# A change to a kernel

A Trainium2 kernel in raw Bass. Each change is traced through the code before it is run; then its result is given, and at the end why.

## The inputs

From the reference program:

~~~python
D_MODEL = 1024
BATCH = 1
SEQ = 512
DEPTH = 2
GRID_W = 64
CTX_LEN = 256
N_MIXERS = 2
HEAD_DIM = 64
N_Q_HEADS = D_MODEL // HEAD_DIM
N_KV_HEADS = N_Q_HEADS // 4
GQA_GROUP = N_Q_HEADS // N_KV_HEADS
Q_DIM = N_Q_HEADS * HEAD_DIM
KV_DIM = N_KV_HEADS * HEAD_DIM
WINDOW = 128
ATTN_BLOCK = 128
ROPE_THETA = 10000.0
ROPE_AXIS_DIM = HEAD_DIM // 2
CONV_WIDTH = 3
D_FF_DENSE = 2816
N_EXPERTS = 8
TOP_K = 2
D_FF_EXPERT = 3584
MOE_BLOCK = 128
LN_EPS = 1e-5
MASK_VALUE = -1e30
DEEPNORM_ALPHA = (2 * DEPTH) ** 0.25
DEEPNORM_BETA = (8 * DEPTH) ** -0.25
N_ATTN_LAYERS = (DEPTH + N_MIXERS - 1) // N_MIXERS
N_CONV_LAYERS = DEPTH // N_MIXERS
N_DENSE_LAYERS = (DEPTH + 1) // 2
N_MOE_LAYERS = DEPTH // 2
kernel_name = 'hybrid_window_gqa_shortconv_moe_dit'
_drawn_inputs = setup_inputs
def setup_inputs(seed: int = 0) -> dict:
    key = jax.random.key(seed)
    ks = jax.random.split(key, 22)
    D = D_MODEL
    def nrm(k, shape, scale):
        return jax.random.normal(k, shape, jnp.float32) * scale
    return {
        'x': nrm(ks[0], (BATCH, SEQ, D), 1.0),
        'c': nrm(ks[1], (BATCH, D), 1.0),
        'ctx': nrm(ks[2], (BATCH, CTX_LEN, D), 1.0),
        'c_ctx': nrm(ks[3], (D,), 1.0),
        'w_mod': nrm(ks[4], (DEPTH, D, 6 * D), 0.5 * D ** -0.5),
        'b_mod': nrm(ks[5], (DEPTH, 6 * D), 0.01),
        'ln_g': 1.0 + nrm(ks[6], (DEPTH, 2, D), 0.02),
        'ln_b': nrm(ks[7], (DEPTH, 2, D), 0.02),
        'attn_w_qkv': nrm(ks[8], (N_ATTN_LAYERS, D, Q_DIM + 2 * KV_DIM), D ** -0.5),
        'attn_w_o': nrm(ks[9], (N_ATTN_LAYERS, Q_DIM, D), Q_DIM ** -0.5 * DEEPNORM_BETA),
        'attn_sink': nrm(ks[10], (N_ATTN_LAYERS, N_Q_HEADS), 0.5),
        'conv_w_in': nrm(ks[11], (N_CONV_LAYERS, D, 3 * D), D ** -0.5),
        'conv_w': nrm(ks[12], (N_CONV_LAYERS, CONV_WIDTH, D), CONV_WIDTH ** -0.5),
        'conv_w_out': nrm(ks[13], (N_CONV_LAYERS, D, D), D ** -0.5 * DEEPNORM_BETA),
        'ffn_w1': nrm(ks[14], (N_DENSE_LAYERS, D, D_FF_DENSE), D ** -0.5),
        'ffn_w3': nrm(ks[15], (N_DENSE_LAYERS, D, D_FF_DENSE), D ** -0.5),
        'ffn_w2': nrm(ks[16], (N_DENSE_LAYERS, D_FF_DENSE, D), D_FF_DENSE ** -0.5 * DEEPNORM_BETA),
        'moe_router': nrm(ks[17], (N_MOE_LAYERS, D, N_EXPERTS), D ** -0.5),
        'moe_w1': nrm(ks[18], (N_MOE_LAYERS, N_EXPERTS, D, D_FF_EXPERT), D ** -0.5),
        'moe_w3': nrm(ks[19], (N_MOE_LAYERS, N_EXPERTS, D, D_FF_EXPERT), D ** -0.5),
        'moe_w2': nrm(ks[20], (N_MOE_LAYERS, N_EXPERTS, D_FF_EXPERT, D), D_FF_EXPERT ** -0.5 * DEEPNORM_BETA),
    }
def setup_inputs(seed=0):
    import zlib
    import numpy as np
    out = dict(_drawn_inputs(seed))
    spreads = {}
    factors = {'ctx': 6.689, 'c_ctx': 3.238, 'b_mod': 6.411, 'attn_sink': 64.0}
    for name, (base, spread) in spreads.items():
        noise = np.random.default_rng([zlib.crc32(name.encode()), seed]).standard_normal(out[name].shape)
        drawn = base * np.exp(spread * noise) if base else spread * noise
        out[name] = __import__('jax').numpy.asarray(drawn.astype(out[name].dtype))
    for name, factor in factors.items():
        out[name] = (out[name] * factor).astype(out[name].dtype)
    return out
~~~

## The kernel

This version passes the check below. Parts that the changes do not touch are left out, as marked.

~~~python
from contextlib import ExitStack, contextmanager
import concourse.bass as bass
from concourse import mybir
F32 = mybir.dt.float32
F32R = mybir.dt.float32r
I32 = mybir.dt.int32
U32 = mybir.dt.uint32
ALU = mybir.AluOpType
ACT = mybir.ActivationFunctionType
AX = mybir.AxisListType
P = 128
D = 1024
KD = D // P
T = 512
CTX = 256
HD = 64
NH = 16
NKV = 4
FF = 2816
NE = 8
FE = 3584
UNIT = 2048
BLK = 128
NBLK = T // BLK
WIN = 3 * BLK
NKEY = CTX + WIN
FF_PARTS = (8, 6, 8)
GROUPS = FE // 512
# ... lines 29 to 34 stand in the diff
MASKED = -1e30
DOWN6 = ([0, 1], [2, 3, 4], [5, 6, 7])
NPAIR = NBLK * NH // 2
# ... lines 38 to 44 left out
MOD_A = 8
MOD_E = 12
MOD_B = 4
# ... lines 48 to 57 left out
N_RC = 272
class Turns:
    def __init__(self):
        self.at, self.levels = {}, []
    def n(self, key):
        v = self.at.get(key, 0) + 1
        self.at[key] = v
        for i, per in self.levels:
            if per.get(key):
                v = i * per[key] + v
        return v
    def skip(self, key, k):
        self.at[key] = self.at.get(key, 0) + k
# ... lines 71 to 74 left out
    def loop(self, eng, count, per, start=0):
        before = dict(self.at)
        with eng.Fori(start, start + count) if isinstance(count, int) else eng.Fori(0, count) as i:
            self.levels.append((i - start if start else i, per))
            yield i
            self.levels.pop()
        for key in set(per) | set(self.at):
            did = self.at.get(key, 0) - before.get(key, 0)
            assert did == per.get(key, 0), (key, did, per.get(key, 0))
            if isinstance(count, int):
                self.at[key] = before.get(key, 0) + count * did
def program(nc, small, xT_in, ctxT_in, rope, maskin, rconst, lnrow, w_mod, w_pre, w_moe, out):
    with ExitStack() as ctx:
        def sem(name):
            return ctx.enter_context(nc.semaphore(name))
        base = 16512
        limit = 229344
        cur = [base]
        def put(name, shape, dt, at=None):
            size = 4
            for s in shape[1:]:
                size *= s
            off = cur[0] if at is None else at
            t = nc.alloc_sbuf_tensor_at(name, shape, dt, offset=off)
            if at is None:
                cur[0] += size
                assert cur[0] <= limit, (name, cur[0])
            else:
                assert at + size <= limit, (name, at + size)
            return t
        RAW = [put(f"raw{i}", [P, UNIT], F32) for i in range(4)]
# ... lines 106 to 109 left out
        o_xz = cur[0]
        XZ = put("xz", [P, KD, T], F32)
        o_ah = cur[0]
        AH = put("ah", [P, KD, T], F32R)
        o_al = cur[0]
        AL = put("al", [P, KD, T], F32R)
        SMALL = put("small", [P, N_SM], F32)
        MOD = put("mod", [P, 2, 2 * 48], F32)
# ... lines 118 to 123 stand in the diff
        LSUM = put("lsum", [P, NH], F32)
        ES = put("es", [P, NH], F32)
        RS = put("rs", [P, NH], F32)
        NSINK = put("nsink", [P, NH], F32)
        CWG = put("cwg", [P, 3, 2], F32)
        cur[0] = (cur[0] + 63) // 64 * 64
        r2 = cur[0]
        Q = put("q", [P, KD, T], F32, r2)
        CX = put("cx", [P, KD, CTX], F32, r2)
# ... lines 133 to 164 left out
        assert r2 + 47104 + 28672 <= limit and r2 + 45152 <= o
        HF = put("hf", [P, KD, T], F32, o_ah)
        HT = put("ht", [P, 4, D], F32, o_al)
        XTH = put("xth", [P, KD, CAP], F32R, o_xz)
        XTL = put("xtl", [P, KD, CAP], F32R, o_xz + 8192)
        XR = put("xr", [P, 4, D], F32, r2)
        RAW += [put(f"raw{i}", [P, UNIT], F32, r2 + 16384 + 8192 * (i - 4)) for i in (4, 5)]
        XG = put("xg", [P, 2, D], F32, r2 + 32768)
        HH = put("hh", [P, 2, CAP], F32R, r2 + 40960)
# ... lines 174 to 179 stand in the diff
        LOB = put("lob", [P, 2, KD, 256], F32R, o_al)
        HI5 = put("hi5", [P, UNIT], F32R, r2 + 49152)
        LO5 = put("lo5", [P, UNIT], F32R, r2 + 57344)
        RT = put("rt", [P, N_RC], F32, r2 + 45088)
        ZT = put("zt", [P, D], F32, r2 + 46176)
# ... lines 185 to 190 left out
        o = r2 + 65536
        LG = put("lg", [P, 4, NE], F32, o + 1088)
        MX = put("mx", [P, 4, 8], F32, o + 1216)
        IX = put("ix", [P, 4, 8], U32, o + 1344)
        IXF = put("ixf", [P, 4, 2], F32, o + 1472)
        OH = put("oh", [P, 2, 4, NE], F32, o + 1504)
        MM = put("mm", [P, 4, NE], F32, o + 1760)
        DD = put("dd", [P, 4, 4], F32, o + 1888)
# ... lines 199 to 213 stand in the diff
        YG = [[put(f"yg{i}{c}", [P, D], F32, base + 16384 + 8192 * i + 4096 * c) for c in range(2)] for i in range(2)]
        ZF = [put(f"zf{i}", [P, D], F32, base + 32768 + 4096 * i) for i in range(4)]
        BST = put("bst", [P, 2, 6], F32, base + 49152)
# ... lines 217 to 223 stand in the diff
        raw_used = [sem(f"raw_used{i}") for i in range(6)]
        hi_ready = [sem(f"hi_ready{i}") for i in range(6)]
        unit_done = [sem(f"unit_done{i}") for i in range(3)]
        pair_free = [sem(f"pair_free{i}") for i in range(3)]
        modw_in, pool_step, mod_sums = sem("w_mod_in"), sem("pool_step"), sem("mod_sums")
        mod_full, mrow_ready = sem("mod_full"), sem("mrow_ready")
        mod_free = sem("mod_free")
        silp_zero, sel_ready, alpha_done, cg_ready = map(sem, ("silp_zero", "sel_ready", "alpha_done", "cg_ready"))
        dve_step = sem("dve_step")
        silc_ready, idr_ready = sem("silc_ready"), sem("idr_ready")
        xz_ready, hf_ready = sem("xz_ready"), sem("hf_ready")
        tmp_ready, ah_ready, al_ready = map(sem, ("tmp_ready", "ah_ready", "al_ready"))
        ctx_tmp, cxh_ready, cxl_ready = map(sem, ("ctx_tmp", "cxh_ready", "cxl_ready"))
        kv_ready, rope_done = sem("kv_ready"), sem("rope_done")
        mid_done, s_full, nm_ready, pr_ready = sem("mid_scores_done"), sem("scores_full"), sem("max_ready"), sem("probs_ready")
        pt_full, pta_ready, ptd_ready, av_done = map(sem, ("pt_full", "pta_ready", "ptd_ready", "av_done"))
        sa_ready, es_ready, rs_ready, rb_full = map(sem, ("sink_arg_ready", "sink_exp_ready", "rsum_ready", "rsum_rows_full"))
        rrow_ready, nt_ready, oh_ready, ol_ready = map(sem, ("rsum_rows_ready", "attn_out_ready", "oh_ready", "ol_ready"))
        z_ready, sq_ready, stats_in, stats_full, m2_ready, var_ready, sd_ready = map(sem, (
            "z_ready", "sq_ready", "stats_in", "stats_full", "m2_ready", "var_ready", "sd_ready"))
        sg_ready, f_ready, fh_ready, fl_ready = map(sem, ("silu_ready", "f_ready", "fh_ready", "fl_ready"))
        cs_ready, yc_ready = sem("cs_ready"), sem("yc_ready")
        lg_full, mask_ready, pos_full, gate_in, gate_exp = map(sem, (
            "logits_full", "choice_ready", "pos_full", "gate_in", "gate_exp"))
        tr_full, tr_free = sem("rows_full"), sem("rows_free")
        dest_ready, routed = sem("dest_ready"), sem("routed")
        zero_ready, zeroed, scattered = sem("zero_ready"), sem("zeroed"), sem("scattered")
# ... lines 251 to 256 stand in the diff
        dg_ready, g2_full, g2_ready = sem("dg_ready"), sem("g2_full"), sem("g2_ready")
        yg_in = [sem(f"yg_in{i}") for i in range(2)]
        yg_free = sem("yg_free")
        z_part, n_ready, zg_ready, out_last = map(sem, ("z_part", "n_ready", "zg_ready", "out_last"))
        v_ready, sdf_ready, out_ready, out_done = map(sem, ("v_ready", "sdf_ready", "out_ready", "out_done"))
# ... lines 262 to 264 left out
        ident = sm("ident")
# ... lines 266 to 274 left out
        def raw8(s):
            return RAW[s][:].rearrange("p (k n) -> p k n", k=KD)
# ... lines 277 to 279 left out
        def ring_per(units):
            per = {}
            for r in SLOT[units]:
# ... lines 283 to 294 stand in the diff
        def times(per, n):
            return {k: v * n for k, v in per.items()}
        def window(b):
# ... lines 298 to 400 left out
        def attention_pe(pe):
# ... lines 402 to 404 left out
            def scores(s):
# ... lines 406 to 408 left out
                first, last = win[0] * BLK, (win[-1] + 1) * BLK
                def part(f, c, n, keys):
                    rows_ = slice(HD * f, HD * f + HD)
# ... lines 412 to 439 left out
            def row_sums(t):
                pe.wait_ge(rs_ready, t + 1)
                for q in range(2):
                    for f in range(2):
                        h = batch_cols(t).start + 2 * q + f
                        ins = pe.matmul(PSF[HD * f:HD * f + HD, ROWS_AT + q * BLK:ROWS_AT + (q + 1) * BLK],
                                        RS[:, h:h + 1].to_broadcast([P, HD]), ident, start=True, stop=True,
                                        skip_group_check=True, tile_position=(0, HD * f))
                return ins
            def turn(p, g):
# ... lines 450 to 455 left out
            def values(p, chunks):
                b, kp, n = p // 8, p % 8 // 4, n_keys(p)
                for c in chunks:
                    for f in range(2):
# ... lines 460 to 462 left out
                        ins = pe.matmul(PS[HD * f:HD * f + HD, 7, (p % 2) * BLK:(p % 2 + 1) * BLK], v,
                                        PTS[p % 2][:, n * f + c, :], start=(c == 0), stop=(c == n - 1),
                                        skip_group_check=True, tile_position=(0, HD * f))
# ... lines 466 to 500 left out
        def _(sp):
            t = Turns()
            sp.dma_start(SMALL[:], small).then_inc(small_in, 16)
            def load(slot, src):
                sp.wait_ge(raw_used[slot], t.n(("raw", slot)))
                sp.dma_start(RAW[slot][:], src).then_inc(raw_loaded[slot], 16)
# ... lines 507 to 516 left out
            sp.dma_start(SIN[:], rope[:, T:2 * T]).then_inc(rope_in, 16)
# ... lines 518 to 523 left out
            for name, count, units in SEGMENTS[2:]:
                per = {k: v for k, v in ring_per(units).items() if k[0] == "raw"}
                if count > 1:
                    with t.loop(sp, count, per) as i:
                        for j, r in enumerate(SLOT[units]):
                            load(r, w_pre[bass.ds(i * units + (u0 + j), 1), :, :].rearrange("o p n -> (o p) n"))
                else:
                    for j, r in enumerate(SLOT[units]):
                        load(r, w_pre[u0 + j])
                u0 += count * units
# ... lines 534 to 564 stand in the diff
            for i in range(4):
                sp.wait_ge(out_ready, i + 1) if i < 3 else sp.wait_ge(out_last, 1)
                sp.dma_start(outv[i], ZF[i][:]).then_inc(out_done, 16)
            sp.wait_ge(out_done, 64)
        @block.gpsimd
        def _(pool):
            pool.wait_ge(ol_ready, 4 * NBLK)
            pool.dma_start(RT[:], rconst).then_inc(rc_in, 16)
            pool.wait_ge(zero_ready, 1)
            with pool.Fori(0, N_ROWS // P) as a:
                pool.dma_start(xg_d[bass.ds(a * P, P), :], ZT[:]).then_inc(zeroed, 16)
            with pool.Fori(NE * CAP // P, N_ROWS // P) as a:
                pool.dma_start(yg_d[bass.ds(a * P, P), :], ZT[:]).then_inc(zeroed, 16)
            pool.wait_ge(zeroed, 16 * (N_ROWS + MAX_OVER * CAP) // P)
# ... lines 579 to 587 left out
            for u in range(n_units):
                n, slot = u // MOD_B, u % (2 * MOD_B)
# ... lines 590 to 594 left out
                pool.tensor_tensor(MT[:], w[:, 0:4], w[:, 4:8], ALU.add).then_inc(pool_step, 1)
# ... lines 596 to 598 left out
                pool.tensor_tensor(MT[:, 0:2], MT[:, 0:2], MT[:, 2:4], ALU.add).then_inc(pool_step, 1)
                pool.wait_ge(pool_step, u * 4 + 3)
                pool.tensor_tensor(MSB[:, slot:slot + 1, :], MT[:, 0:1, :], MT[:, 1:2, :], ALU.add).then_inc(pool_step, 1)
                pool.wait_ge(pool_step, u * 4 + 4)
                pool.sem_inc(mod_sums, 1)
            pool.sem_inc(raw_used[3], 1)
            pool.wait_ge(dest_ready, 1)
            pool.wait_ge(tr_free, 4)
            for c in range(2):
                for i in range(4):
                    pool.indirect_dma_start(xg_d[:, :], bass.IndirectOffsetOnAxis(ap=DI[:, c, i:i + 1], axis=0),
                                            HT[:, i, :], None).then_inc(scattered, 16)
            pool.wait_ge(scattered, 16 * 8)
# ... lines 612 to 623 stand in the diff
            with pool.Fori(0, NE - 1) as e:
# ... lines 625 to 644 stand in the diff
                pool.wait_ge(n_ready, i + 1)
                pool.tensor_tensor(ZF[i][:], ZF[i][:], LNR[:, 0, :], ALU.mult).then_inc(zg_ready, 1)
                pool.wait_ge(zg_ready, i + 1)
                pool.tensor_tensor(ZF[i][:], ZF[i][:], LNR[:, 1, :], ALU.add).then_inc(out_ready, 1)
        @block.scalar
        def _(act):
            t = Turns()
            def full_split(r, h):
                act.wait_ge(raw_loaded[r], t.n(("raw", r)) * 16)
                act.wait_ge(unit_done[h], t.n(("hs", h)))
                act.activation(HI[h][:], RAW[r][:], ACT.Copy).then_inc(hi_ready[h], 1)
            def done(h):
                act.wait_ge(unit_done[h], t.n(("ud", h)) + 1)
            for s in raw_used:
                act.sem_inc(s, 1)
            for s in unit_done:
                act.sem_inc(s, 1)
            for s in pair_free:
# ... lines 663 to 668 stand in the diff
            act.wait_ge(silp_zero, 1)
            act.activation(SILP[:, :, 0:2], sm("cc").rearrange("p (k v) -> p k v", v=2), ACT.Silu).then_inc(silc_ready, 1)
            act.activation(IDR[:], ident, ACT.Copy).then_inc(idr_ready, 1)
            def mod_row(p):
                act.wait_ge(raw_used[2 * (p % 2) + 1], 2 + p // 2)
                act.activation(MP[p][:], PS[:, p, :], ACT.Copy).then_inc(mrow_ready, 1)
# ... lines 675 to 680 left out
            def mod_part(e):
                act.wait_ge(raw_used[3], 4 + e)
                act.wait_ge(mod_full, 1)
                act.activation(MP[e][:], PS[:, 6, :], ACT.Copy).then_inc(mrow_ready, 1)
            cnt = {"tmp": 0}
# ... lines 686 to 720 left out
            for name, count, units in SEGMENTS:
# ... lines 722 to 784 left out
                if name == "co":
                    layer_norm(3)
                    for k in range(KD):
                        act.wait_ge(tmp_ready, cnt["tmp"] + k + 1)
                        act.activation(HF[:, k, :], XZ[:, k, :], ACT.Identity, bias=COEF[:, 3, 1, k:k + 1],
                                       scale=COEF[:, 3, 0, k:k + 1]).then_inc(hf_ready, 1)
                        act.wait_ge(hf_ready, k + 1)
                        scale_x(3, k)
            def high(j):
                r, h = WHERE[j]
                act.wait_ge(raw_loaded[r], t.n(("raw", r)) * 16)
                act.activation(HI_OF[j], raw8(r), ACT.Copy).then_inc(hi_ready[h], 1)
            act.wait_ge(unit_done[0], t.n(("hs", 0)))
            high(0)
            act.wait_ge(unit_done[1], t.n(("hs", 1)))
            high(1)
            act.wait_ge(gate_in, 1)
            act.activation(DD[:, 1, :], DD[:, 0, :], ACT.Exp).then_inc(gate_exp, 1)
            for i in range(8):
                act.wait_ge(tr_full, i + 1)
                dst = HT[:, i, :] if i < 4 else XR[:, i - 4, :]
                act.activation(dst.rearrange("p (b n) -> p b n", b=2), PS[:, 2 + 2 * (i % 2):4 + 2 * (i % 2), :],
                               ACT.Copy).then_inc(tr_free, 1)
            act.wait_ge(tr_free, 8)
            act.sem_inc(pair_free[1], 1)
            act.sem_inc(pair_free[2], 1)
            act.wait_ge(routed, 1)
            act.wait_ge(unit_done[2], t.n(("hs", 2)))
            act.preload_act_table(ACT.Silu)
            def silu(q):
                act.wait_ge(up_done[q], t.n(("up", q)))
# ... lines 816 to 821 stand in the diff
                act.wait_ge(xt_full, t.n("xt"))
                act.activation(XTH[:, 2 * q:2 * q + 2, :].rearrange("p k n -> p (k n)"), PS[:, q, :],
                               ACT.Copy).then_inc(xth_ready, 1)
            def result(r):
                act.wait_ge(y_full, r)
                act.wait_ge(ys_free, r)
                act.activation(YS[:, 0, :].rearrange("p (b n) -> p b n", b=2), PS[:, 4:6, :], ACT.Copy).then_inc(ys_a, 1)
# ... lines 829 to 852 left out
            turn = dict(RAW_TURN)
# ... lines 854 to 860 left out
            with t.loop(act, NE - 1, turn_e) as e:
                with t.loop(act, GROUPS - 1, turn):
                    group()
                group(e + 1)
# ... lines 865 to 870 stand in the diff
                    for j in range(5):
                        high(j)
                    for i in range(4):
                        token_tiles(i)
                    with t.loop(act, GROUPS - 1, turn):
# ... lines 876 to 878 left out
            act.activation(G2R[:].rearrange("p (b n) -> p b n", b=2), PS[:, 0:2, :], ACT.Copy).then_inc(g2_ready, 1)
            for i in range(4):
                act.wait_ge(yg_in[i % 2], 32 * (i // 2 + 1))
                act.activation(ZF[i][:], YG[i % 2][0][:], ACT.Copy, scale=GA[:, 0, i:i + 1]).then_inc(z_part, 1)
# ... lines 883 to 885 left out
        def _(dve):
            t = Turns()
            def step(ins):
                ins.then_inc(dve_step, 1)
                dve.wait_ge(dve_step, t.n("step"))
# ... lines 891 to 896 left out
            def mod_batch(n):
                first = MOD_A + MOD_E + n * MOD_B
# ... lines 899 to 1011 left out
            for name, count, units in SEGMENTS:
# ... lines 1013 to 1026 left out
                elif name == "q":
                    per = dict(ringp)
                    per.update({"step": 6, "rope": 4, ("rel", id(pair_free[0])): 1, ("rel", id(pair_free[1])): 1})
                    with t.loop(dve, count, per) as i:
                        for j, h in enumerate(svs):
# ... lines 1032 to 1035 left out
                            for c in range(2):
                                dst = Q[:, bass.ds(i * 4 + (2 * j + c), 1), :].rearrange("p o n -> p (o n)")
# ... lines 1038 to 1099 left out
                else:
# ... lines 1101 to 1109 left out
                    tiles = DOWN6 if name == "dn1" else [[2 * j, 2 * j + 1] for j in range(4)]
# ... lines 1111 to 1113 left out
                    for j, h in enumerate(svs):
# ... lines 1115 to 1118 left out
                        for k in tiles[j]:
                            bank = k % 4
                            ins = residual(k, PS[:, bank, :], gate)
                            if lastpart:
# ... lines 1123 to 1125 left out
                                if k % 2:
                                    dve.sem_inc(pair_free[bank // 2], 1)
                                sums(k)
                            else:
                                step(ins)
                                if k % 2:
                                    dve.sem_inc(pair_free[bank // 2], 1)
                    if lastpart:
                        stage = {"o": 1, "dn2": 2, "co": 3}[name]
                        norm_start(stage)
                        dve.sem_inc(mod_free, 1)
# ... lines 1137 to 1140 left out
                        else:
                            for k in range(KD):
                                dve.tensor_tensor(XZ[:, k, :], XZ[:, k, :], RSTD[:], ALU.mult).then_inc(tmp_ready, 1)
            def low_part(j):
                r, h = WHERE[j]
                dve.wait_ge(hi_ready[h], t.n(("hs", h)))
                dve.tensor_tensor(LO_OF[j], raw8(r), HI_OF[j].bitcast(F32), ALU.subtract).then_inc(raw_used[r], 1)
            low_part(0)
            low_part(1)
            dve.wait_ge(lg_full, 1)
            dve.tensor_copy(LG[:, 0:2, :], PS[:, 0:2, 0:NE])
            step(dve.tensor_copy(LG[:, 2:4, :], PS[:, 6:8, 0:NE]))
            dve.sem_inc(pair_free[0], 1)
# ... lines 1154 to 1162 left out
            dve.tensor_tensor(MM[:], OH[:, 0], OH[:, 1], ALU.add).then_inc(mask_ready, 1)
            dve.tensor_tensor(DD[:, 0, :], MX[:, :, 1], MX[:, :, 0], ALU.subtract).then_inc(gate_in, 1)
            dve.wait_ge(gate_exp, 1)
            step(dve.tensor_scalar(DD[:, 2, :], DD[:, 1, :], 1.0, None, ALU.add))
            step(dve.reciprocal(GA[:, 0, :], DD[:, 2, :]))
            step(dve.tensor_tensor(GA[:, 1, :], DD[:, 1, :], GA[:, 0, :], ALU.mult))
            dve.wait_ge(pos_full, 1)
            step(dve.tensor_copy(RF[:, 0:8], PS[:, 0, 32:40]))
# ... lines 1171 to 1176 stand in the diff
                dve.tensor_tensor(PB[:, i, :], PS[:, 0, 8 * i:8 * i + 8], RT[:, 264:272], ALU.add)
                ins = dve.tensor_tensor(PT1[:, i, :], PT1[:, i, :], ADJ[:], ALU.mult)
            step(ins)
            dve.sem_inc(pair_free[0], 1)
            step(dve.tensor_tensor(PB[:], PB[:], PT1[:], ALU.add))
            for c in range(2):
                step(dve.tensor_tensor(PT1[:], OH[:, c], PB[:], ALU.mult))
                step(dve.tensor_reduce(DF[:, c, :], PT1[:], AX.X, ALU.add))
            dve.tensor_copy(DI[:], DF[:]).then_inc(dest_ready, 1)
            step(dve.tensor_copy(RF[:, 11:12], OV[:, 1, 7:8]))
# ... lines 1187 to 1193 stand in the diff
                dve.wait_ge(se_ready, t.n("se"))
                dve.tensor_tensor(HE[:], SE[:], up_view(q, 1), ALU.mult).then_inc(he_ready, 1)
            def hidden(q):
                dve.wait_ge(hh_ready, t.n("hh"))
                dve.tensor_tensor(HL[:].rearrange("p a n -> p (a n)"), PS[:, 2 * q, :],
                                  HH[:].rearrange("p a n -> p (a n)").bitcast(F32), ALU.subtract).then_inc(hl_ready, 1)
# ... lines 1200 to 1205 stand in the diff
            def result(r):
                dve.wait_ge(y_full, r)
                dve.wait_ge(ys_free, r)
                dve.tensor_copy(YS[:, 1, :].rearrange("p (b n) -> p b n", b=2), PS[:, 6:8, :]).then_inc(ys_b, 1)
# ... lines 1210 to 1234 left out
            turn = {("hs", h): 1 for _, h in WHERE.values()}
# ... lines 1236 to 1251 left out
            n_over = dve.value_load(RI[0:1, 11:12], min_val=0, max_val=MAX_OVER)
# ... lines 1253 to 1298 left out
        def _(pe):
# ... lines 1300 to 1326 left out
            def mod_unit(r, outs):
                pe.wait_ge(raw_loaded[r], t.n(("raw", r)) * 16)
                for k in range(KD):
                    j = 32 * (k % 4)
                    ins = pe.matmul(outs[j:j + 32, :], SILP[:, k, :], raw8(r)[:, k, :], start=(k < 4), stop=(k >= 4),
                                    skip_group_check=True, tile_position=(0, j))
# ... lines 1333 to 1354 left out
            def mod_cols(e):
# ... lines 1356 to 1358 left out
                for c in range(4):
                    at = 4 * e + c
                    ins = pe.matmul(PS[:, 7, at:at + 1], MP[e][:, c * P:(c + 1) * P], SEL[:, 0:1], start=True, stop=True,
                                    skip_group_check=True)
# ... lines 1363 to 1378 left out
            for name, count, units in SEGMENTS:
# ... lines 1380 to 1384 left out
                if name == "kv":
                    for r, h, j in pos:
# ... lines 1387 to 1400 left out
                        else:
                            pair(2)
                            for m in range(6):
                                bank, col = 3 + m // 2, (m % 2) * 256
# ... lines 1405 to 1480 left out
            def rows(i):
# ... lines 1482 to 1485 left out
                src = HF if i < 4 else XZ
# ... lines 1487 to 1499 left out
            for j in range(4):
                ins = pe.matmul(PS[:, 0, 32:40], ones, MM[:, j, :], start=(j == 0), stop=(j == 3),
                                skip_group_check=True)
# ... lines 1503 to 1507 left out
            def arrived(j):
                r, _ = WHERE[j]
                pe.wait_ge(raw_used[r], t.n(("raw", r)) + 1)
            def token_tiles(i):
                q = XT_ORDER[i]
                for k in (2 * q, 2 * q + 1):
                    for s in range(2):
# ... lines 1515 to 1524 stand in the diff
                    for i, k in enumerate(ks):
                        if r is not None and s == 0 and i % 2 == 0:
                            pe.wait_ge(xtl_ready, r * 4 - (3 - i // 2))
# ... lines 1528 to 1545 stand in the diff
                        for b in range(2):
                            ins = three(PS[:, 4 + 2 * s + b, :], HH[:, k, cols_], HL[:, k, cols_],
                                        hi[:, k, b * 512:(b + 1) * 512], lo[:, k, b * 512:(b + 1) * 512],
                                        first and k == 0, True)
# ... lines 1550 to 1598 stand in the diff
                                skip_group_check=True)
            ins.then_inc(g2_full, 1)
def kernel(**inputs):
# ... lines 1602 to 1619 left out
    up = np.stack([w1, w3], axis=2).reshape(FF // P, P, UNIT)
# ... lines 1621 to 1631 left out
    for name, count, units in SEGMENTS:
# ... lines 1633 to 1644 left out
    def put(name, v):
        lo, hi = SM[name]
        small[:, lo:hi] = v.reshape(P, hi - lo)
# ... lines 1648 to 1687 left out
~~~

## The check

Each version is built for the chip and then run in the instruction-level simulator with its race detector on. The run must end, and the outputs must be finite and agree with the reference within bounds. A version can fail by a data race, a semaphore race, a deadlock, NaN or inf, wrong values, a read of memory that it has not written, or a refusal by the build. The simulator fills memory that was never written with NaN and refuses most reads of bytes that still belong to an earlier tile. The race detector takes semaphore waits and drains, with what follows from them, as order. Queue order serves between TensorE's matmuls and transposes, except in the row-tile case below; on another engine it does not order a compute instruction's write after an earlier compute instruction's read, whatever the distance. It also counts as data races, when nothing orders them, two engines on one PSUM bank and 32-partition quadrant, reads included; two matmuls from different row tiles of one tiling mode into one bank and quadrant; and two Pool instructions in which different Q7 cores both read or both write the same 16 partitions, the cores being counted from each operand's start partition. A wait on an engine's compute instruction covers its earlier compute instructions. Most reads of SBUF or PSUM bytes last written under another tensor's name are refused, padding included.

## Change 1, to the kernel above

~~~diff
--- before.py
+++ after.py
@@ -29,6 +29,9 @@
 CAP = 256
 MAX_OVER = 2 * T // (CAP + 1)
 N_ROWS = (NE + MAX_OVER) * CAP
+PIECE = 32
+PIECES = 2
+N_YROWS = N_ROWS + NE * PIECES * PIECE
 ALPHA = 4 ** 0.25
 EPS = 1e-5
 SCALE = HD ** -0.5
@@ -118,6 +121,7 @@
         COEF = put("coef", [P, 4, 4, KD], F32)
         CG = put("cg", [P, KD], F32)
         SILC = put("silc", [P, KD, 2], F32)
+        o_idr = cur[0]
         IDR = put("idr", [P, P], F32R)
         NRM = put("nrm", [P, NH], F32)
         NM = put("nm", [P, NH], F32)
@@ -174,6 +178,8 @@
         HL = put("hl", [P, 2, CAP], F32R, r2 + 43008)
         SE = put("se", [P, 2, CAP], F32, r2 + 45056)
         HE = put("he", [P, 2, CAP], F32, r2 + 47104)
+        RAWP = [put("rawp0", [P, 2, KD, 256], F32, base), put("rawp1", [P, 2, KD, 256], F32, r2 + 16384)]
+        HTF = put("htf", [P, 2, PIECES * PIECE], F32, o_idr)
         HIA = put("hia", [P, 2, KD, 256], F32R, o_hi)
         LOA = put("loa", [P, 2, KD, 256], F32R, o_lo)
         HIB = put("hib", [P, 2, KD, 256], F32R, o_ah)
@@ -199,15 +205,19 @@
         PB = put("pb", [P, 4, NE], F32, o + 1952)
         PT1 = put("pt1", [P, 4, NE], F32, o + 2080)
         DF = put("df", [P, 2, 4], F32, o + 2208)
-        RF = put("rf", [P, 16], F32, o + 2240)
-        OV = put("ov", [P, 3, NE], F32, o + 2304)
-        ADJ = put("adj", [P, NE], F32, o + 2400)
+        OV = put("ov", [P, 3, NE], F32, o + 2240)
+        ADJ = put("adj", [P, NE], F32, o + 2336)
+        RF = put("rf", [P, 28], F32, o + 2368)
+        BEYOND = put("beyond", [P, 4, NE], F32, o)
+        SHIFT = put("shift", [P, 2, NE], F32, o + 128)
+        XTF = put("xtf", [P, KD, PIECES * PIECE], F32, o)
         YS = put("ys", [P, 2, D], F32, r2 + 68608)
-        o = r2 + 68000 // 32 * 32
+        o = r2 + 68096
         DI = put("di", [P, 2, 4], U32, o)
         GA = put("ga", [P, 2, 4], F32, o + 32)
-        RI = put("ri", [P, 16], I32, o + 64)
-        assert o + 128 <= limit
+        RI = put("ri", [P, 28], I32, o + 64)
+        DIY = put("diy", [P, 2, 4], U32, o + 192)
+        assert o + 224 <= r2 + 68608
         LNR = put("lnr", [P, 2, D], F32, base)
         G2R = put("g2r", [P, D], F32, base + 8192)
         DG = put("dg", [P, KD, P], F32, base + 12288)
@@ -217,7 +227,7 @@
         BAG = put("bag", [P, 4], F32, base + 49280)
         PS = ctx.enter_context(nc.psum_tensor("ps", [P, 8, 512], F32))
         xg_d = nc.dram_tensor("dispatched_x", [N_ROWS, D], F32).ap()
-        yg_d = nc.dram_tensor("expert_y", [N_ROWS, D], F32).ap()
+        yg_d = nc.dram_tensor("expert_y", [N_YROWS, D], F32).ap()
         small_in, xin, cxin, rope_in, mask_in, rc_in, lnr_in = map(sem, (
             "small_in", "x_in", "ctx_in", "rope_in", "mask_in", "routing_const_in", "lnrow_in"))
         raw_loaded = [sem(f"raw_loaded{i}") for i in range(6)]
@@ -251,6 +261,8 @@
         ht_full = sem("ht_full")
         xg_in, xt_full, xth_ready, xtl_ready = map(sem, ("xg_in", "xt_full", "xth_ready", "xtl_ready"))
         se_ready, he_ready, hh_ready, hl_ready = map(sem, ("se_ready", "he_ready", "hh_ready", "hl_ready"))
+        up_raw_free = [sem("up_first_raw_free"), sem("up_second_raw_free")]
+        down_raw_free = [sem("down_first_raw_free"), sem("down_second_raw_free")]
         up_done = [sem("up_first_done"), sem("up_second_done")]
         y_full, ys_a, ys_b, ys_free, y_out = map(sem, ("y_full", "ys_a", "ys_b", "ys_free", "y_out"))
         y_done, pool_turn = sem("expert_y_done"), sem("pool_turn")
@@ -283,12 +295,14 @@
                 for key in ("raw", "hs", "ud"):
                     per[(key, r)] = per.get((key, r), 0) + 1
             return per
-        WHERE = {0: (0, 0), 1: (1, 1), 5: (2, 5), 2: (3, 3), 3: (4, 4), 4: (5, 2)}
+        WHERE = {0: (0, 0), 1: (1, 1), 5: (2, 5), 4: (3, 2), 2: (4, 3), 3: (5, 4)}
+        FREED = {0: up_raw_free[0], 2: up_raw_free[1], 4: down_raw_free[0], 5: down_raw_free[1]}
         HI_OF = {0: HIA[:, 0], 1: HIA[:, 1], 2: HIB[:, 0], 3: HIB[:, 1], 4: HI[2][:].rearrange("p (k n) -> p k n", k=KD),
                  5: HI5[:].rearrange("p (k n) -> p k n", k=KD)}
         LO_OF = {0: LOA[:, 0], 1: LOA[:, 1], 2: LOB[:, 0], 3: LOB[:, 1], 4: LO[2][:].rearrange("p (k n) -> p k n", k=KD),
                  5: LO5[:].rearrange("p (k n) -> p k n", k=KD)}
         RAW_TURN = {("raw", r): 1 for r in range(6)}
+        LOAD_TURN = {**RAW_TURN, **{("freed", j): 1 for j in FREED}}
         XT_ORDER = (0, 1, 3, 2)
         def up_view(q, half):
             return PS[:, 2 * q:2 * q + 2, 256 * half:256 * half + 256]
@@ -534,31 +548,35 @@
             t.skip(("raw", 3), 1)
             def unit(i):
                 return w_moe[bass.ds(i, 1), :, :].rearrange("o p n -> (o p) n") if not isinstance(i, int) else w_moe[i]
+            def expert_unit(j, src):
+                if j in FREED:
+                    sp.wait_ge(FREED[j], t.n(("freed", j)))
+                load(WHERE[j][0], src)
             def first_units(at, units):
                 for j in units:
-                    load(WHERE[j][0], unit(at + j))
+                    expert_unit(j, unit(at + j))
             def next_units(at):
                 for j in (0, 1):
-                    load(WHERE[j][0], unit(at + (6 + j)))
-                load(WHERE[5][0], unit(at + 5))
+                    expert_unit(j, unit(at + (6 + j)))
+                expert_unit(5, unit(at + 5))
                 for j in (2, 3, 4):
-                    load(WHERE[j][0], unit(at + (6 + j)))
-            first_units(0, (0, 1, 2))
+                    expert_unit(j, unit(at + (6 + j)))
+            first_units(0, (0, 1, 4))
             sp.wait_ge(stats_in, 3)
-            first_units(0, (3, 4))
+            first_units(0, (2, 3))
             sp.wait_ge(routed, 1)
             sp.wait_ge(xg_in, 16)
-            with t.loop(sp, NE * GROUPS - 1, RAW_TURN) as g:
+            with t.loop(sp, NE * GROUPS - 1, LOAD_TURN) as g:
                 next_units(g * 6)
-            load(WHERE[5][0], unit((NE * GROUPS - 1) * 6 + 5))
+            expert_unit(5, unit((NE * GROUPS - 1) * 6 + 5))
             n_over = sp.value_load(RI[0:1, 11:12], min_val=0, max_val=MAX_OVER)
             with sp.If(n_over > 0):
-                with t.loop(sp, n_over, times(RAW_TURN, GROUPS)) as x:
+                with t.loop(sp, n_over, times(LOAD_TURN, GROUPS)) as x:
                     e = sp.value_load(RI[0:1, bass.ds(x + 8, 1)], min_val=0, max_val=NE - 1)
                     first_units(e * (6 * GROUPS), (0, 1, 2, 3, 4))
-                    with t.loop(sp, GROUPS - 1, RAW_TURN) as g:
+                    with t.loop(sp, GROUPS - 1, LOAD_TURN) as g:
                         next_units(e * (6 * GROUPS) + g * 6)
-                    load(WHERE[5][0], unit(e * (6 * GROUPS) + (6 * GROUPS - 1)))
+                    expert_unit(5, unit(e * (6 * GROUPS) + (6 * GROUPS - 1)))
             sp.wait_ge(y_done, 1)
             sp.dma_start(LNR[:], lnrow.rearrange("p (a n) -> p a n", a=2)).then_inc(lnr_in, 16)
             outv = out[0].rearrange("(t p) d -> t p d", p=P)
@@ -612,12 +630,19 @@
             def rows(buf, i):
                 at = slice(i * CAP, (i + 1) * CAP) if isinstance(i, int) else bass.ds(i * CAP, CAP)
                 return buf[at, :].rearrange("(s p) n -> p s n", p=P)
-            def store(i, n):
+            def store(i, n, landed, pieces):
                 pool.wait_ge(ys_a, n + 1)
                 pool.wait_ge(ys_b, n + 1)
                 pool.sem_inc(pool_turn, 1)
                 pool.dma_start(rows(yg_d, i), YS[:]).then_inc(y_out, 16)
-                pool.wait_ge(y_out, n * 16)
+                if pieces:
+                    at = i * (PIECES * PIECE) + N_ROWS
+                    for c in range(4):
+                        dst = yg_d[bass.ds(at, PIECES * PIECE), c * 256:(c + 1) * 256]
+                        pool.dma_start(dst.rearrange("(a p) n -> p a n", a=PIECES),
+                                       YS[c * PIECE:(c + 1) * PIECE, 1, 0:512].rearrange("p (a n) -> p a n", a=PIECES)
+                                       ).then_inc(y_out, 16)
+                pool.wait_ge(y_out, landed)
                 pool.sem_inc(ys_free, 1)
             pool.wait_ge(routed, 1)
             pool.dma_start(XG[:], rows(xg_d, 0)).then_inc(xg_in, 16)
@@ -625,20 +650,22 @@
                 pool.wait_ge(xt_full, e * 4 + 4)
                 pool.sem_inc(pool_turn, 1)
                 pool.dma_start(XG[:], rows(xg_d, e + 1)).then_inc(xg_in, 16)
-                store(e, e + 1)
-            store(NE - 1, NE)
+                store(e, e + 1, e * 80 + 80, True)
+            pool.sem_inc(xg_in, 16)
+            store(NE - 1, NE, NE * 80, True)
             n_over = pool.value_load(RI[0:1, 11:12], min_val=0, max_val=MAX_OVER)
             with pool.If(n_over > 0):
+                pool.wait_ge(xt_full, NE * 4 + 4)
                 with pool.Fori(0, n_over) as x:
                     pool.dma_start(XG[:], rows(xg_d, x + NE)).then_inc(xg_in, 16)
-                    store(x + NE, x + (NE + 1))
+                    store(x + NE, x + (NE + 1), x * 16 + (NE * 80 + 16), False)
             pool.sem_inc(y_done, 1)
             for i in range(4):
                 if i >= 2:
                     pool.wait_ge(yg_free, i - 1)
                 for c in range(2):
                     pool.indirect_dma_start(YG[i % 2][c][:, :], None, yg_d[:, :],
-                                            bass.IndirectOffsetOnAxis(ap=DI[:, c, i:i + 1], axis=0)
+                                            bass.IndirectOffsetOnAxis(ap=DIY[:, c, i:i + 1], axis=0)
                                             ).then_inc(yg_in[i % 2], 16)
             pool.wait_ge(lnr_in, 16)
             for i in range(3):
@@ -663,6 +690,8 @@
                 act.sem_inc(s, 1)
             act.sem_inc(mod_free, 1)
             act.sem_inc(ys_free, 1)
+            for s in up_raw_free + down_raw_free:
+                act.sem_inc(s, 1)
             act.sem_inc(ys_a, 1)
             act.wait_ge(small_in, 16)
             act.activation(SILC[:].rearrange("p k v -> p (k v)"), sm("cc"), ACT.Silu)
@@ -816,6 +845,8 @@
                 act.activation(SE[:], up_view(q, 0), ACT.Silu).then_inc(se_ready, 1)
             def hidden(q):
                 act.wait_ge(ht_full, t.n("ht"))
+                act.activation(HTF[:], PS[:, 2 * q, :].rearrange("p (k n) -> p k n", k=2)[:, :, P:P + PIECES * PIECE],
+                               ACT.Copy)
                 act.activation(HH[:].rearrange("p a n -> p (a n)"), PS[:, 2 * q, :], ACT.Copy).then_inc(hh_ready, 1)
             def token_tiles(i):
                 q = XT_ORDER[i]
@@ -865,6 +896,7 @@
             with t.loop(act, GROUPS - 1, turn):
                 group()
             last_group(NE)
+            t.skip("xt", 4)
             n_over = act.value_load(RI[0:1, 11:12], min_val=0, max_val=MAX_OVER)
             with act.If(n_over > 0):
                 with t.loop(act, n_over, turn_e) as x:
@@ -1171,6 +1203,7 @@
             step(dve.tensor_scalar(OV[:, 0, :], RF[:, 0:8], float(CAP), None, ALU.is_gt))
             step(dve.tensor_tensor_scan(OV[:, 1, :], RT[:, 0:8], OV[:, 0, :], 0.0, ALU.mult, ALU.add))
             step(dve.tensor_scalar(ADJ[:], OV[:, 1, :], float(CAP), float((NE - 2) * CAP), ALU.mult, ALU.add))
+            dve.tensor_scalar(BEYOND[:].rearrange("p t e -> p (t e)"), PS[:, 0, 0:32], float(P), None, ALU.is_ge)
             dve.tensor_scalar(PT1[:].rearrange("p t e -> p (t e)"), PS[:, 0, 0:32], float(CAP), None, ALU.is_ge)
             step(dve.tensor_tensor(ADJ[:], ADJ[:], RT[:, 264:272], ALU.subtract))
             for i in range(4):
@@ -1187,7 +1220,24 @@
             for x in range(MAX_OVER):
                 step(dve.tensor_scalar(OV[:, 2, :], OV[:, 1, :], float(x), None, ALU.is_le))
                 step(dve.tensor_reduce(RF[:, 8 + x:9 + x], OV[:, 2, :], AX.X, ALU.add))
-            step(dve.tensor_copy(RI[:, 0:12], RF[:, 0:12]))
+            cnt = RF[:, 0:8]
+            for i, low_end in enumerate((P, P + PIECE)):
+                step(dve.tensor_scalar(SHIFT[:, 0, :], cnt, float(low_end), None, ALU.is_gt))
+                step(dve.tensor_scalar(SHIFT[:, 1, :], cnt, float(low_end + PIECE), None, ALU.is_le))
+                step(dve.tensor_tensor(RF[:, 12 + 8 * i:20 + 8 * i], SHIFT[:, 0, :], SHIFT[:, 1, :], ALU.mult))
+            step(dve.tensor_copy(RI[:], RF[:]))
+            step(dve.tensor_tensor(SHIFT[:, 0, :], RF[:, 12:20], RF[:, 20:28], ALU.add))
+            step(dve.tensor_scalar(SHIFT[:, 1, :], RT[:, 264:272], PIECES * PIECE / CAP - 1.0, float(N_ROWS - P),
+                                   ALU.mult, ALU.add))
+            step(dve.tensor_tensor(SHIFT[:, 0, :], SHIFT[:, 0, :], SHIFT[:, 1, :], ALU.mult))
+            for i in range(4):
+                ins = dve.tensor_tensor(BEYOND[:, i, :], BEYOND[:, i, :], SHIFT[:, 0, :], ALU.mult)
+            step(ins)
+            step(dve.tensor_tensor(PB[:], PB[:], BEYOND[:], ALU.add))
+            for c in range(2):
+                step(dve.tensor_tensor(PT1[:], OH[:, c], PB[:], ALU.mult))
+                step(dve.tensor_reduce(DF[:, c, :], PT1[:], AX.X, ALU.add))
+            step(dve.tensor_copy(DIY[:], DF[:]))
             dve.wait_ge(tr_free, 8)
             dve.sem_inc(routed, 1)
             def gated(q):
@@ -1200,6 +1250,8 @@
             def token_tiles(i):
                 q = XT_ORDER[i]
                 dve.wait_ge(xth_ready, t.n("xth"))
+                dve.tensor_copy(XTF[:, 2 * q:2 * q + 2, :],
+                                PS[:, q, :].rearrange("p (k n) -> p k n", k=2)[:, :, P:P + PIECES * PIECE])
                 dve.tensor_tensor(XTL[:, 2 * q:2 * q + 2, :].rearrange("p k n -> p (k n)"), PS[:, q, :],
                                   XTH[:, 2 * q:2 * q + 2, :].rearrange("p k n -> p (k n)").bitcast(F32),
                                   ALU.subtract).then_inc(xtl_ready, 1)
@@ -1515,10 +1567,22 @@
                         ins = pe.transpose(PS[:, q, (k % 2) * CAP + s * P:(k % 2) * CAP + (s + 1) * P],
                                            XG[:, s, k * P:(k + 1) * P], ident)
                 ins.then_inc(xt_full, 1)
-            def up(q, tiles, r=None):
+            def up(q, tiles, pieces, r=None):
                 for j in (2 * q, 2 * q + 1):
                     arrived(j)
                 hi, lo = ((HIA, LOA), (HIB, LOB))[q]
+                if pieces and r is not None:
+                    pe.wait_ge(xtl_ready, r * 4)
+                for a in range(pieces):
+                    outs = PS[:, 2 * q + 1, :].rearrange("p (h n) -> p h n", h=2)[:, :, 64 * a:64 * a + 64]
+                    for k in range(KD):
+                        for c in range(4):
+                            at = slice(c * PIECE, (c + 1) * PIECE)
+                            ins = pe.matmul(outs[at], XTF[:, k, a * PIECE:(a + 1) * PIECE],
+                                            RAWP[q][:, :, k, 64 * c:64 * c + 64], start=(k == 0), stop=(k == KD - 1),
+                                            skip_group_check=True, tile_position=(0, c * PIECE))
+                if pieces:
+                    ins.then_inc(up_raw_free[q], 1)
                 ks = [k for i in XT_ORDER for k in (2 * i, 2 * i + 1)] if r is not None else list(range(KD))
                 for s in range(tiles):
                     cols_ = slice(s * P, (s + 1) * P)
@@ -1528,18 +1592,35 @@
                         ins = three(PS[:, 2 * q + s, :], XTH[:, k, cols_], XTL[:, k, cols_],
                                     hi[:, :, k, :], lo[:, :, k, :], i == 0, i == KD - 1)
                 ins.then_inc(up_done[q], 1)
-            def turn_hidden(q, tiles):
+            def turn_hidden(q, tiles, pieces):
                 pe.wait_ge(he_ready, t.n("he"))
+                for a in range(pieces):
+                    for c in range(4):
+                        to = slice(64 * (c % 2), 64 * (c % 2) + 64)
+                        col = (c // 2) * CAP + P + a * PIECE
+                        pe.matmul(PS[to, 2 * q, col:col + PIECE], HE[:, 1, 64 * a:64 * a + 64],
+                                  ident[:, c * PIECE:(c + 1) * PIECE], start=True, stop=True, skip_group_check=True,
+                                  tile_position=(0, 64 * (c % 2)))
                 for k in range(2):
                     for s in range(tiles):
                         ins = pe.transpose(PS[:, 2 * q, k * CAP + s * P:k * CAP + (s + 1) * P],
                                            HE[:, s, k * P:(k + 1) * P], ident)
                 ins.then_inc(ht_full, 1)
-            def down(q, tiles, first=False):
+            def down(q, tiles, pieces, first=False):
                 arrived(4 + q)
                 pe.wait_ge(hl_ready, t.n("hl"))
                 hi = (HI[2], HI5)[q][:].rearrange("p (k n) -> p k n", k=2)
                 lo = (LO[2], LO5)[q][:].rearrange("p (k n) -> p k n", k=2)
+                raw = RAW[WHERE[4 + q][0]][:].rearrange("p (k n) -> p k n", k=2)
+                for a in range(pieces):
+                    for k in range(2):
+                        for c in range(4):
+                            at = slice(c * PIECE, (c + 1) * PIECE)
+                            ins = pe.matmul(PS[at, 6, 256 * a:256 * a + 256], HTF[:, k, a * PIECE:(a + 1) * PIECE],
+                                            raw[:, k, 256 * c:256 * c + 256], start=(first and a == 0 and k == 0),
+                                            stop=True, skip_group_check=True, tile_position=(0, c * PIECE))
+                if pieces:
+                    ins.then_inc(down_raw_free[q], 1)
                 for k in range(2):
                     for s in range(tiles):
                         cols_ = slice(s * P, (s + 1) * P)
@@ -1550,49 +1631,58 @@
                 return ins
             turn = {("raw", r): 1 for r in range(6)}
             turn.update({"he": 2, "hl": 2})
-            def expert(tiles, r, more):
-                up(0, tiles, r)
-                turn_hidden(0, tiles)
-                up(1, tiles)
+            def expert(tiles, pieces, r, following=True):
+                rows_ = (tiles, pieces)
+                if not pieces:
+                    for s in up_raw_free + down_raw_free:
+                        pe.sem_inc(s, GROUPS)
+                up(0, *rows_, r)
+                turn_hidden(0, *rows_)
+                up(1, *rows_)
                 pe.wait_ge(ys_a, r)
                 pe.wait_ge(ys_b, r)
-                down(0, tiles, True)
-                turn_hidden(1, tiles)
+                down(0, *rows_, True)
+                turn_hidden(1, *rows_)
                 with t.loop(pe, GROUPS - 1, turn):
-                    up(0, tiles)
-                    down(1, tiles)
-                    turn_hidden(0, tiles)
-                    up(1, tiles)
-                    down(0, tiles)
-                    turn_hidden(1, tiles)
-                if more:
+                    up(0, *rows_)
+                    down(1, *rows_)
+                    turn_hidden(0, *rows_)
+                    up(1, *rows_)
+                    down(0, *rows_)
+                    turn_hidden(1, *rows_)
+                if following:
                     pe.wait_ge(xg_in, r * 16 + 16)
                     for i in range(3):
                         token_tiles(i)
-                down(1, tiles).then_inc(y_full, 1)
-                if more:
+                down(1, *rows_).then_inc(y_full, 1)
+                if following:
                     token_tiles(3)
-            def either(e, r, more):
-                count = pe.value_load(RI[0:1, bass.ds(e, 1)], min_val=0, max_val=T)
-                saved = dict(t.at)
-                with pe.If(count < P + 1):
-                    expert(1, r, more)
-                t.at = saved
-                with pe.If(count > P):
-                    expert(2, r, more)
             pe.wait_ge(xg_in, 16)
             for i in range(4):
                 token_tiles(i)
-            with t.loop(pe, NE - 1, times(turn, GROUPS)) as e:
-                either(e, e + 1, True)
-            either(NE - 1, NE, False)
+            with t.loop(pe, NE, times(turn, GROUPS)) as e:
+                count = pe.value_load(RI[0:1, bass.ds(e, 1)], min_val=0, max_val=T)
+                one_piece = pe.value_load(RI[0:1, bass.ds(e + 12, 1)], min_val=0, max_val=1)
+                two_pieces = pe.value_load(RI[0:1, bass.ds(e + 20, 1)], min_val=0, max_val=1)
+                saved = dict(t.at)
+                with pe.If(count < P + 1):
+                    expert(1, 0, e + 1)
+                t.at = dict(saved)
+                with pe.If(one_piece > 0):
+                    expert(1, 1, e + 1)
+                t.at = dict(saved)
+                with pe.If(two_pieces > 0):
+                    expert(1, 2, e + 1)
+                t.at = dict(saved)
+                with pe.If(count > P + PIECES * PIECE):
+                    expert(2, 0, e + 1)
             n_over = pe.value_load(RI[0:1, 11:12], min_val=0, max_val=MAX_OVER)
             with pe.If(n_over > 0):
                 with t.loop(pe, n_over, times(turn, GROUPS)) as x:
-                    pe.wait_ge(xg_in, x * 16 + 16 * (NE + 1))
+                    pe.wait_ge(xg_in, x * 16 + 16 * (NE + 2))
                     for i in range(4):
                         token_tiles(i)
-                    expert(2, x + (NE + 1), False)
+                    expert(2, 0, x + (NE + 1), False)
             pe.wait_ge(dg_ready, 1)
             for k in range(KD):
                 ins = pe.matmul(PS[:, k // 4, (k % 4) * P:(k % 4 + 1) * P], mean_w, DG[:, k, :], start=True, stop=True,
~~~

### Trace

1. Hunks in order.
 - Constants: `PIECE = 32`, `PIECES = 2`, `N_YROWS` adds 8*64 = 512 rows.
 - `o_idr` names IDR's offset. New aliases are `RAWP` over raw0/raw1 and raw4/raw5, and `HTF` over IDR.
 - Routing scratch: OV, ADJ and RF move; RF and RI grow to 28; BEYOND, SHIFT, XTF and DIY are new.
 - `yg_d` gets `N_YROWS` rows. Four raw-free semaphores are added.
 - `WHERE` moves units 2, 3, 4 to raw4, raw5, raw3. `FREED` and `LOAD_TURN` are added.
 - SP loads through `expert_unit`. Pool's `store` adds four piece DMAs (80 per expert), an extra `xg_in` increment, and gathers through DIY.
 - ACT preloads the semaphores, copies HTF, and skips four "xt" turns.
 - DVE computes BEYOND, the flags and DIY, and copies XTF.
 - PE adds piece matmuls in `up`, `turn_hidden` and `down`, plus four branches per expert.

2. Space. XTF takes 8*64*4 = 2048 B, from r2+65536 to r2+67584. RF starts at +2368 (r2+67904) and takes 112 B, ending at r2+68016, below DI at r2+68096. RI lies at +64..+176 and DIY at +192..+224, ending at r2+68320, below YS at r2+68608. ADJ ends at o+2368, exactly where RF begins. HTF takes 2*64*4 = 512 B, the size of IDR. The fit is exact.

3. Are RI's new columns written before `RI[:]` copies all of RF? MAX_OVER = 1024//257 = 3, so columns 8..10 come from the loop, 11 from the copy of OV, 0..7 from the counts, 12..19 from i=0 and 20..27 from i=1. All 28 have writers, each stepped.

4. Row arithmetic of DIY. The shift is N_ROWS-128 + e*256*(64/256-1) = N_ROWS-128-192e. For an expert that takes pieces, a token at e*256+pos with pos>=128 goes to N_ROWS+64e+(pos-128). Pool stores at `i * (PIECES * PIECE) + N_ROWS`, the same row. For e=7, pos=191 this is N_ROWS+511, the last row.

5. Do XTF writes land on live routing scratch? XTF covers BEYOND, SHIFT, LG, MX, IX, IXF, OH, MM, DD and the start of PB. DVE's earlier work is stepped through `DIY`, ACT's use of DD passed `gate_exp`, and PE's matmuls on MM passed `pos_full`. DVE's own waits cover these. Left-out readers of this region cannot be judged.

6. Piece matmul geometry in `up`. Output is `outs[at]`, 32 partitions by [2,64], bank 2q+1. The stationary operand is XTF, K=128 by M=32; the tile position is (0, 32c), matching the output start partition. All use row tile 0 and different quadrants. `start=(k == 0)` for a=1 clears bits after a=0 has finished. `turn_hidden` puts hidden columns 64(c%2).. at block c//2, which matches c*64 = (c//2)*128+64(c%2).

7. `down`: bank 6, columns 256a. `start` fires only at a=0, k=0 for each c, clearing the bank for that quadrant. Then a=1 finds clear bits and overwrites, as the Trainium skill's PSUM page describes. Later groups accumulate. The output at partition 32c+p, column 256a+n is read back by Pool as token 32a+p, column 256c+n, so placement agrees.

8. HTF life. ACT writes HTF just before HH; `hh_ready`, then DVE's `hl_ready`, reach PE before `down`. The next HTF write waits `ht_full`, whose increment follows the previous `down` on PE. XTF is rewritten after `xth_ready` of the next expert, which follows PE's last `up(1)`. Ordered.

9. `xg_in` at the end. The DMAs bring it to 128, and Pool adds 16 after `store(6)`. Expert 6's result follows PE's wait for 7*16+16 = 128, so the real load cannot be mistaken for the extra increment. The overflow wait x*16+160 equals 144+16 for x=0. Deadlock is not seen; DVE reaches xtl 32 after eight experts and 36 for x=0, which is 9*4.

10. Raw buffer release. FREED[0] precedes loads of j=0 and 1 on SP, and FREED[2] precedes 2 and 3. Experts without pieces do `pe.sem_inc(s, GROUPS)`, seven at once. Could that bulk increment fire while the previous expert's piece matmul is in flight? The Trainium skill says in its PSUM page that a sequencer-only increment does not wait for matmul completion. This leaves a possible early release or semaphore race, but only after a piece expert has run; the branch loads between them do not visibly wait on the matmul. It stays a suspicion.

11. Who writes RAWP? The read is `RAWP[q][:, :, k, 64 * c:64 * c + 64]`, of tensors "rawp0" and "rawp1". The writer is `expert_unit`, which calls `load(WHERE[j][0], src)`, which does `sp.dma_start(RAW[slot][:], src)` under names "raw0", "raw1", "raw4" and "raw5". Addresses agree: raw0 at base, raw1 at base+8192, raw4 at r2+16384, raw5 at r2+24576. The names do not. No added line writes RAWP under its own name, and the name is new in this change.

12. Does another alias escape the same question? HIA and HIB are written by ACT through `HI_OF` under those names and read by PE under them, and LOA and LOB likewise. HTF and XTF are written and read under their own names. In `down`, `raw = RAW[...]` keeps the DMA's name. Only RAWP is read under a name that nobody wrote.

13. Is the branch taken? 512 tokens with two choices over 8 experts average 128. A count in 129..192 for some expert is almost certain, and then `one_piece` or `two_pieces` is 1. The first piece matmul of `up(0)` reads rawp0, whose bytes were last written as raw0 and raw1. The check refuses this read.

14. Weighing. Step 11's refusal is certain at the first piece expert, on every schedule. Step 10's hazard needs such an expert already finished and is only possible. Arithmetic, space and counts close. The forecast is a refused read of bytes held by another tensor.

Verdict before the run: it reads memory that it has not written, or goes out of bounds (chance of passing: 21 in 100).

### Result

The version read memory that it had not written, or went out of bounds.

~~~text
RuntimeError: Attempt to read data for sbuf tensor rawp0_128 (id: 85) accessed memory that's potentially conflicting with
  - raw0_49 (line 101, 
~~~

## Trying a fix

Step 11 found it: `rawp0_128`, id 85, is the first `RAWP` tensor, and `raw0_49` holds some of its bytes; the message is cut at "(line 101, ". The piece operand must come from `RAW` under the DMA's name. The bulk release of step 10 is ordered too.

~~~diff
--- before.py
+++ after.py
@@ -179,5 +179,4 @@
         SE = put("se", [P, 2, CAP], F32, r2 + 45056)
         HE = put("he", [P, 2, CAP], F32, r2 + 47104)
-        RAWP = [put("rawp0", [P, 2, KD, 256], F32, base), put("rawp1", [P, 2, KD, 256], F32, r2 + 16384)]
         HTF = put("htf", [P, 2, PIECES * PIECE], F32, o_idr)
         HIA = put("hia", [P, 2, KD, 256], F32R, o_hi)
@@ -1576,10 +1575,12 @@
                 for a in range(pieces):
                     outs = PS[:, 2 * q + 1, :].rearrange("p (h n) -> p h n", h=2)[:, :, 64 * a:64 * a + 64]
-                    for k in range(KD):
-                        for c in range(4):
-                            at = slice(c * PIECE, (c + 1) * PIECE)
-                            ins = pe.matmul(outs[at], XTF[:, k, a * PIECE:(a + 1) * PIECE],
-                                            RAWP[q][:, :, k, 64 * c:64 * c + 64], start=(k == 0), stop=(k == KD - 1),
-                                            skip_group_check=True, tile_position=(0, c * PIECE))
+                    for h in range(2):
+                        raw = raw8(WHERE[2 * q + h][0])
+                        for k in range(KD):
+                            for c in range(4):
+                                at = slice(c * PIECE, (c + 1) * PIECE)
+                                ins = pe.matmul(outs[at, h, :], XTF[:, k, a * PIECE:(a + 1) * PIECE],
+                                                raw[:, k, 64 * c:64 * c + 64], start=(k == 0), stop=(k == KD - 1),
+                                                skip_group_check=True, tile_position=(0, c * PIECE))
                 if pieces:
                     ins.then_inc(up_raw_free[q], 1)
@@ -1635,5 +1636,5 @@
                 rows_ = (tiles, pieces)
                 if not pieces:
-                    for s in up_raw_free + down_raw_free:
+                    for s in up_raw_free + down_raw_free[:1]:
                         pe.sem_inc(s, GROUPS)
                 up(0, *rows_, r)
@@ -1642,4 +1643,6 @@
                 pe.wait_ge(ys_a, r)
                 pe.wait_ge(ys_b, r)
+                if not pieces:
+                    pe.sem_inc(down_raw_free[1], GROUPS)
                 down(0, *rows_, True)
                 turn_hidden(1, *rows_)
~~~

Each half now reads its own `RAW` tensor. The halves run one after the other, so the second `start` clears bits of a finished sum only, and the last matmul still releases both buffers. The late `down_raw_free[1]` increment follows the `ys_a` wait, hence the previous expert's last `down(1)`; the unit 5 load that group 0 needs does not wait for it. The remaining risk is a race or wrong value in piece code that the refusal hid. Chance of passing: 77 in 100.

The patched version stopped with an error in the simulator.

~~~text
RuntimeError: Attempt to update semaphore #196 xg_in but it's being used by a software dma
~~~

### A second try, on top of the first

The `rawp0` refusal is gone, so the first try cured its fault; another that it hid now shows. The message says that semaphore #196, `xg_in`, may not be updated, because a software DMA uses it. Pool's `dma_start` into `XG` completes on `xg_in`. The change added `pool.sem_inc(xg_in, 16)` after the expert loop, on the same semaphore, to carry PE past `pe.wait_ge(xg_in, r * 16 + 16)` for `r = NE`. Eight loads give 128 and that wait asks for 144. The missing 16 must come from a DMA. A ninth load, of row block `NE`, supplies it once `xt_full` reaches `NE * 4`, when PE has read expert 7's rows out of `XG`. Making PE skip the wait would need a branch in the shared loop, or the last expert outside the loop, as before the change. No other printed `sem_inc` touches a semaphore that a DMA increments.

~~~diff
--- before.py
+++ after.py
@@ -651,5 +651,6 @@
                 pool.dma_start(XG[:], rows(xg_d, e + 1)).then_inc(xg_in, 16)
                 store(e, e + 1, e * 80 + 80, True)
-            pool.sem_inc(xg_in, 16)
+            pool.wait_ge(xt_full, NE * 4)
+            pool.dma_start(XG[:], rows(xg_d, NE)).then_inc(xg_in, 16)
             store(NE - 1, NE, NE * 80, True)
             n_over = pool.value_load(RI[0:1, 11:12], min_val=0, max_val=MAX_OVER)
~~~

The count stays 144 after expert 7 and 160 for the first overflow block, so no wait changes. Block `NE` exists and was zeroed before the scatter, so its rows are written and finite. The load precedes `store(NE - 1)`, as in the loop, and PE waits for it before the last transposes, which nobody copies out. The refused update came late in the run, after Pool's expert loop; a race or wrong value in the piece path can still show. Chance of passing: 77 in 100.

The patched version passed the check.

The run confirms both repairs in the simulator; the patched version was not run on a chip. A real ninth load of `XG` cures the refused update of `xg_in`, at the price of a load whose rows nobody uses: with overflow, Pool loads block `NE` again before PE transposes it for use. The split piece matmuls satisfy the naming rule over the same weight bytes, and give up one matmul over both halves for two. That first repair only satisfies the check: the products are the same as through the alias. The later `down_raw_free[1]` increment was not tested alone, so it is not proven necessary.

## Why change 1 failed

The rule that decides the failing version is the check's own: most reads of SBUF or PSUM bytes last written under another tensor's name are refused, this matmul's among them. Before the change no printed matmul read the raw weights through a second name.

The runs showed a second fault, with its own rule. The simulator refuses an instruction's update of a semaphore that a software DMA is using. Only Pool's DMA completions incremented `xg_in` before the change, and PE's turn for the last expert waited for no further load.

On a chip the aliased read would return the same weight bytes, since both names compute the same addresses in the code: this fault would do no harm.

The trace in hindsight. The forecast was right, for the right cause. Step 11 decided it, and step 12 narrowed it to the one aliased name. The sizes, the row shift N_ROWS-128-192e and 9*4 = 36 recount correctly.

Step 9 counted `xg_in` correctly, 128 and then 144, but did not ask whether Pool may add to that semaphore by instruction. The first try's run shows that it may not.

Step 13 rested on a guess about expert counts; the refused read shows that some expert took a piece branch. Step 5 left unprinted readers open.

Step 10's early release is not settled by these results. The waits on `he_ready` and `hl_ready` already order the bulk increments of three of the semaphores after the previous expert's piece matmuls. They do not cover the last `down(1)`, which releases `down_raw_free[1]`. In the patched version that increment follows the waits on `ys_a` and `ys_b`. No run shows whether the old place would have raced.

To carry over. When a change adds an alias over existing buffers and reads through it, check that the DMA or instruction that last fills those bytes writes under the same tensor name, since this check refuses most such reads even where addresses and layout agree. When it balances a count with an increment by instruction, check also that the semaphore is not one that a software DMA increments.
